# A change to a kernel

A Trainium2 kernel in Tile. Each change is traced through the code before it is run; then its result is given, and at the end why.

## The inputs

From the reference program:

~~~python
D_MODEL = 1024
BATCH = 1
SEQ = 1024
DEPTH = 2
CHUNK = 64
RW_HEAD_DIM = 64
RW_WIDTH = D_MODEL // 2
RW_HEADS = RW_WIDTH // RW_HEAD_DIM
DECAY_LORA = 64
AAA_LORA = 64
AT_HEAD_DIM = 64
AT_WIDTH = D_MODEL // 2
AT_HEADS = AT_WIDTH // AT_HEAD_DIM
LEFT_CHUNKS = 8
BAND_CHUNKS = LEFT_CHUNKS + 1
REL_CLIP = 2 * CHUNK
SG_CHUNK = 128
SG_WIDTH = D_MODEL
SG_GROUPS = 8
SG_GROUP_DIM = SG_WIDTH // SG_GROUPS
SHIFT_WIDTH = 3 * RW_WIDTH + DECAY_LORA + AAA_LORA
EVEN_IN = SHIFT_WIDTH + RW_WIDTH + 4 * AT_WIDTH
EVEN_MIX = RW_WIDTH + AT_WIDTH
ODD_IN = 3 * SG_WIDTH
RMS_EPS = 1e-6
LN_EPS = 1e-5
GN_EPS = 64e-5
NEG_INF = -1e30
kernel_name = "hybrid_rwkv7_chunkattn_gmlp_encoder"
_first_inputs = setup_inputs
_narrow_inputs = setup_inputs
~~~

The reference program's inputs, by name, type and shape:

~~~text
x: float32 [1, 1024, 1024]
norm_g: float32 [2, 1024]
w_in_e: float32 [1, 1024, 4224]
shift_mu: float32 [1, 1664]
rw_w0: float32 [1, 512]
rw_w2: float32 [1, 64, 512]
rw_a0: float32 [1, 512]
rw_a2: float32 [1, 64, 512]
rw_kk: float32 [1, 512]
rw_ka: float32 [1, 512]
rw_rk: float32 [1, 8, 64]
rw_lnx_g: float32 [1, 512]
rw_lnx_b: float32 [1, 512]
att_bias: float32 [1, 8, 257]
w_out_e: float32 [1, 1024, 1024]
w_in_o: float32 [1, 1024, 3072]
sg_ln_g: float32 [1, 1024]
sg_ln_b: float32 [1, 1024]
sg_w: float32 [1, 8, 128, 128]
sg_b: float32 [1, 8, 128]
w_out_o: float32 [1, 1024, 1024]
final_g: float32 [1024]
~~~

## The kernel

This version passes the check below. Parts that the changes do not touch are left out, as marked.

~~~python
from contextlib import ExitStack
import concourse.bass as bass
import concourse.tile as tile
from concourse import bass_utils, mybir
from concourse.masks import make_identity
from concourse._compat import with_exitstack
F32 = mybir.dt.float32
F32R = mybir.dt.float32r
I32 = mybir.dt.int32
BF16 = mybir.dt.bfloat16
AF = mybir.ActivationFunctionType
ALU = mybir.AluOpType
AX = mybir.AxisListType
PSUM = bass.MemoryType.PSUM
DRAM = bass.MemoryType.DRAM
P = 128
T = 1024
D = 1024
KO = 8
NPAIR = 4
C = 64
NPRE = 2
LEAD = 3
NEARLY = 3
FILLS = [6] * 8
QB = [96, 0, 0, 0]
QC = [[10, 10, 10]] * 4
W0SCALE = 0.6065306597126334
def f32(ap):
    return ap.bitcast(F32)
def rsqrt_small(nc, pool, out, v, tag):
    shp = list(v.shape)
    t = pool.tile(shp, F32, tag=tag, name="rsq_t")
    nc.vector.tensor_single_scalar(out.bitcast(I32), v.bitcast(I32), 1, op=ALU.arith_shift_right)
    nc.vector.tensor_scalar(out.bitcast(I32), out.bitcast(I32), -1, 0x5F3759DF, op0=ALU.mult, op1=ALU.add)
    if shp[1] == 1:
        h = pool.tile(shp, F32, tag=tag + "h", name="rsq_h")
        nc.vector.tensor_single_scalar(h, v, -0.5, op=ALU.mult)
    for _ in range(3):
        if shp[1] == 1:
            nc.vector.scalar_tensor_tensor(t, out, h, out, op0=ALU.mult, op1=ALU.mult)
        else:
            nc.vector.tensor_mul(t, out, out)
            nc.vector.scalar_tensor_tensor(t, t, -0.5, v, op0=ALU.mult, op1=ALU.mult)
        nc.vector.scalar_tensor_tensor(out, t, 1.5, out, op0=ALU.add, op1=ALU.mult)
@with_exitstack
def trunk_kernel(
    ctx, tc, x, norm_g, w_in_e, shift_mu, rw_w0, rw_w2, rw_a0, rw_a2, rw_kk, rw_ka, rw_rk,
    rw_lnx_g, rw_lnx_b, att_bias, w_out_e, w_in_o, sg_ln_g, sg_ln_b, sg_w, sg_b,
    w_out_o, final_g, out, dbg=None,
):
    nc = tc.nc
    x = x[0]
    out = out[0]
    cp = ctx.enter_context(tc.tile_pool(name="const", bufs=1))
    dr = ctx.enter_context(tc.tile_pool(name="dram", bufs=1, space=DRAM))
    xp = ctx.enter_context(tc.tile_pool(name="xn", bufs=1, side="right"))
    fl = ctx.enter_context(tc.tile_pool(name="fl", bufs=1, side="right"))
    ident = cp.tile([P, P], F32, name="ident")
    make_identity(nc, ident)
    gmask = cp.tile([P, P], F32, name="gmask")
    nc.vector.memset(gmask, 1.0)
    for r in range(2):
        for q in range(2):
            blk = gmask[64 * r:64 * r + 64, 64 * q:64 * q + 64]
            nc.gpsimd.affine_select(
                out=blk, in_=blk, compare_op=ALU.is_ge, fill=0.0,
                base=-1 if q == 0 else 0, pattern=[[1, 64]], channel_multiplier=-1)
    rows = [
        (norm_g.rearrange("a (r c) -> (a r) c", c=P), 16),
        (shift_mu.rearrange("a (r c) -> (a r) c", c=P), 13),
        (rw_w0.rearrange("a (r c) -> (a r) c", c=P), 4),
        (rw_a0.rearrange("a (r c) -> (a r) c", c=P), 4),
        (rw_kk.rearrange("a (r c) -> (a r) c", c=P), 4),
        (rw_ka.rearrange("a (r c) -> (a r) c", c=P), 4),
        (rw_rk.rearrange("a (r h) c -> (a r) (h c)", h=2), 4),
        (rw_lnx_g.rearrange("a (r c) -> (a r) c", c=P), 4),
        (rw_lnx_b.rearrange("a (r c) -> (a r) c", c=P), 4),
        (sg_ln_g.rearrange("a (r c) -> (a r) c", c=P), 8),
# ... lines 80 to 82 left out
    ca = pi.enter_context(tc.tile_pool(name="ca", bufs=1))
    p0_ = ExitStack()
    p0 = p0_.enter_context(tc.tile_pool(name="p0", bufs=1))
    prow = ca.tile([P, P], F32, name="prow")
    nc.vector.memset(prow, 0.0)
    bones = ca.tile([P, P], F32, name="bones")
# ... lines 89 to 91 left out
    smask = ca.tile([P, 8, 64], F32, name="smask")
# ... lines 93 to 99 left out
    def load_params():
        for (ap, n), o in zip(rows, offs):
            nc.sync.dma_start(prow[o:o + n, :], ap)
        nc.sync.dma_start(w2a2[0:64, :], rw_w2[0])
        nc.sync.dma_start(w2a2[64:128, :], rw_a2[0])
    par = cp.tile([P, nrow], F32, name="par")
    O_G, O_MU, O_W0, O_A0, O_KK, O_KA, O_RK, O_LG, O_LB, O_SG = offs
    def col(off, j):
        return par[:, off + j:off + j + 1]
    w2a2 = ca.tile([P, 512], F32, name="w2a2")
    omm = cp.tile([P, 13], F32, name="omm")
    hw0 = cp.tile([P, 4], F32, name="hw0")
    ha0 = cp.tile([P, 4], F32, name="ha0")
    hka = cp.tile([P, 4], F32, name="hka")
    oka = cp.tile([P, 4], F32, name="oka")
    hlg = cp.tile([P, 4], F32, name="hlg")
    hlb = cp.tile([P, 4], F32, name="hlb")
    rkb = ca.tile([P, 4, P], F32, name="rkb")
    def derive():
        nc.vector.tensor_scalar(omm, par[:, O_MU:O_MU + 13], -1.0, 1.0, op0=ALU.mult, op1=ALU.add)
        for dst, off in ((hw0, O_W0), (ha0, O_A0), (hka, O_KA), (hlg, O_LG), (hlb, O_LB)):
            nc.vector.tensor_single_scalar(dst, par[:, off:off + 4], 0.5, op=ALU.mult)
        nc.vector.tensor_scalar(oka, par[:, O_KA:O_KA + 4], -0.5, 1.0, op0=ALU.mult, op1=ALU.add)
        for p in range(4):
            nc.vector.tensor_scalar(rkb[:, p, :], bones, col(O_RK, p), 0.5, op0=ALU.mult, op1=ALU.mult)
    def dtile(name, shape):
        return dr.tile(shape, F32, name=name)
# ... lines 127 to 139 left out
    def load_w(wp, src, c0, n=P):
        wh = wp.tile([P, KO, n], F32R, tag="wh", name="wh", bufs=2)
        wl = wp.tile([P, KO, n], F32R, tag="wl", name="wl", bufs=2)
        src = src[:, c0:c0 + n].rearrange("(k p) c -> p k c", p=P)
        for i in range(2):
            ks = slice(4 * i, 4 * i + 4)
            raw = wp.tile([P, 4, n], F32, tag="wraw", name="wraw", bufs=2)
            nc.sync.dma_start(raw, src[:, ks])
            nc.scalar.copy(wh[:, ks], raw)
            nc.gpsimd.tensor_tensor(wl[:, ks], raw, f32(wh[:, ks]), op=ALU.subtract)
        return wh, wl
    def run(steps):
        for _ in steps:
            pass
    class Fill:
        def __init__(self):
            self.steps, self.mark, self.fresh = None, None, False
            self.order = mybir.DependencyInfo(mybir.DependencyClass.NoSync, mybir.DependencyReason.SCHED_ONLY)
        def pump(self, n, mark):
            self.mark, self.fresh = mark, True
            for _ in range(n):
                next(self.steps, None)
            self.mark = None
        def __call__(self, inst, start):
            if self.mark is not None and (self.fresh or start):
                tc.add_manual_dep(inst.ins, self.mark.ins.name, self.order, reason="issue order")
                self.fresh = False
    fill = Fill()
    def mm3_steps(ps, ah, al, bh, bl, nk=KO):
        for k in range(nk):
            fill(nc.tensor.matmul(ps, lhsT=ah(k), rhs=bh(k), start=(k == 0), stop=False), k == 0)
            yield
            fill(nc.tensor.matmul(ps, lhsT=ah(k), rhs=bl(k), start=False, stop=False), False)
            yield
            fill(nc.tensor.matmul(ps, lhsT=al(k), rhs=bh(k), start=False, stop=(k == nk - 1)), False)
            if k < nk - 1:
                yield
    def mm3(*args):
        run(mm3_steps(*args))
    xH = xp.tile([P, KO, T], F32R, tag="xH", name="xH")
    xL = xp.tile([P, KO, T], F32R, tag="xL", name="xL")
    pw = ExitStack()
    wp = pw.enter_context(tc.tile_pool(name="wts", bufs=2, side="right"))
    pa = ExitStack()
    ps_acc = pa.enter_context(tc.tile_pool(name="ps_acc", bufs=2, space=PSUM))
    pr = ExitStack()
    ps_m = pr.enter_context(tc.tile_pool(name="ps_m", bufs=2, space=PSUM))
    ps_zy = pr.enter_context(tc.tile_pool(name="ps_zy", bufs=1, space=PSUM))
    ps_u = pr.enter_context(tc.tile_pool(name="ps_u", bufs=1, space=PSUM))
    ps_s = pr.enter_context(tc.tile_pool(name="ps_s", bufs=1, space=PSUM))
    ps_x = pr.enter_context(tc.tile_pool(name="ps_x", bufs=1, space=PSUM))
    def rms_scale(pool, xt, dg):
        ssq = pool.tile([P, 1], F32, tag="ssq", name="ssq", bufs=3)
        rstd = pool.tile([P, 1], F32, tag="rstd", name="rstd", bufs=3)
        junk = pool.tile([P, D], BF16, tag="junk", name="junk", bufs=2)
        nc.scalar.activation(junk, xt, AF.Square, accum_out=ssq)
        nc.vector.tensor_scalar(ssq, ssq, 1.0 / D, 1e-6, op0=ALU.mult, op1=ALU.add)
        rsqrt_small(nc, pool, rstd, ssq, "rsq0")
        nc.vector.tensor_scalar_mul(dg, ident, rstd)
    def norm_t(pool, psp, tag, xts, goff, xH, xL, hf):
        dgs = []
        for i in range(4):
            dg = pool.tile([P, P], F32, tag="ndg", name="ndg", bufs=5)
# ... lines 203 to 205 left out
        for c in range(KO):
            pst = psp.tile([P, 4, P], F32, tag=tag, name="pst")
# ... lines 208 to 213 left out
    xt0 = [p0.tile([P, D], F32, tag="xt", name="xt", bufs=8) for _ in range(8)]
# ... lines 215 to 220 left out
    psp = ps_zy.tile([P, P], F32, tag="zy", name="psp")
# ... lines 222 to 227 left out
    def proj_cm(*args, **kw):
        run(proj_steps(*args, **kw))
    def proj_steps(src, c0, evac, w=None, step=512):
        wh, wl = w or load_w(wp, src, c0)
        for hf in range(2):
            ps = ps_acc.tile([P, 512], F32, tag="acc", name="acc")
            for o in range(0, 512, step):
                sl = slice(hf * 512 + o, hf * 512 + o + step)
                yield from mm3_steps(ps[:, o:o + step], lambda k: wh[:, k, :], lambda k: wl[:, k, :],
                                     lambda k: xH[:, k, sl], lambda k: xL[:, k, sl])
                if o + step < 512:
                    yield
            evac(ps, hf)
            yield
    pcs = cp.tile([P, 16, 4], F32, name="pcs")
    Sst = [cp.tile([P, 4, P], F32, name=f"S{i}") for i in range(2)]
    for i in range(2):
        nc.gpsimd.memset(Sst[i], 0.0)
    ra = pi.enter_context(tc.tile_pool(name="ra", bufs=2, reuse_waits="tile"))
    def shifted(dsts, j):
        prev = [None]
        def evac(ps, hf):
            tm = ra.tile([P, 513], F32, tag="tm", name="tm", bufs=2)
            nc.scalar.activation(tm[:, 1:513], ps, AF.Copy, scale=col(O_MU, j))
            if hf == 0:
                nc.gpsimd.memset(tm[:, 0:1], 0.0)
            else:
                nc.gpsimd.tensor_copy(tm[:, 0:1], prev[0][:, 512:513])
            prev[0] = tm
            nc.vector.scalar_tensor_tensor(
                dsts[hf], ps, omm[:, j:j + 1], tm[:, 0:512], op0=ALU.mult, op1=ALU.add)
        return evac
    def gate_evac(dst):
        def evac(ps, hf):
            th = fl.tile([P, 512], F32, tag="gt", name="th", bufs=3)
            nc.scalar.activation(th, ps, AF.Tanh, scale=0.5)
            gt = fl.tile([P, 512], F32, tag="gt", name="gt", bufs=3)
            nc.vector.scalar_tensor_tensor(gt, th, 1.0, ps, op0=ALU.add, op1=ALU.mult)
            nc.sync.dma_start(dst[:, hf * 512:hf * 512 + 512], gt)
        return evac
    wad = ra.tile([P, T], F32, tag="wad", name="wad", bufs=1)
    sh_wad = shifted([wad[:, 0:512], wad[:, 512:1024]], 12)
    def lora_evac(ps, hf):
        sh_wad(ps, hf)
        sl = slice(hf * 512, hf * 512 + 512)
        nc.scalar.activation(wad[0:64, sl], wad[0:64, sl], AF.Tanh)
    proj_cm(w_in_e[0], 1536, lora_evac, w_lora)
    BIG = 1e30
    sk = dr.tile([8, P, 512], F32, name="sk")
    rows_d = dr.tile([6, T], F32, name="rows_d")
    bQ_d = [dr.tile([P, 256], F32, name=f"bQ_d{h}") for h in range(8)]
    bT_d = [dr.tile([P, 256], F32, name=f"bT_d{h}") for h in range(8)]
    bTap = lambda h: bass.AP(sk.tensor, sk.offset + 128 + h * P * 512, [[511, P], [1, 256]])
    def att_tables():
        ab = ra.tile([8, 257], F32, tag="tb", name="ab", bufs=3)
        nc.sync.dma_start(ab, att_bias[0])
        ext = ra.tile([8, 384], F32, tag="tb", name="ext", bufs=3)
# ... lines 285 to 287 left out
        for h in range(8):
            bt_ = ra.tile([P, 256], F32, tag="tb", name="bt_", bufs=3)
# ... lines 290 to 292 left out
            pt = ps_u.tile([P, 256], F32, tag="uy", name="pt")
            nc.tensor.transpose(pt[:, 128:256], bt_[:, 0:128], ident)
            nc.tensor.transpose(pt[:, 0:128], bt_[:, 128:256], ident)
            bq_ = ra.tile([P, 256], F32, tag="tb", name="bq_", bufs=3)
            nc.scalar.copy(bq_, pt)
            nc.sync.dma_start(bQ_d[h], bq_)
        for i, (val, lo, hi) in enumerate([(0.0, 0, 0), (0.0, 0, 0), (1.0, 64, 128), (1.0, 0, 128),
                                           (1.0, 0, 128), (BIG, 0, 64)]):
            xf = ra.tile([1, 512], F32, tag="tb", name="xf", bufs=3)
            xr = ra.tile([1, 512], F32R, tag="tb", name="xr", bufs=3)
# ... lines 303 to 309 left out
    for p in range(NPAIR):
        rT = [ra.tile([P, 512], F32, tag="rT", name="rT", bufs=4) for _ in range(2)]
        kT = [ra.tile([P, 512], F32, tag="kT", name="kT", bufs=4) for _ in range(2)]
        vT = [ra.tile([P, 512], F32, tag="vT", name="vT", bufs=4) for _ in range(2)]
# ... lines 314 to 316 left out
        rs = ra.tile([P, T], F32, tag="rs", name="rs", bufs=1)
        for hf in range(2):
            sq = ra.tile([P, 512], F32, tag="sq", name="sq", bufs=2)
            nc.scalar.activation(sq, kT[hf], AF.Square, scale=col(O_KK, p))
            psn = ps_m.tile([P, 512], F32, tag="m", name="psn")
# ... lines 322 to 325 left out
        for hf in range(2):
# ... lines 327 to 329 left out
            psw = ps_m.tile([P, 512], F32, tag="m", name="psw")
            nc.tensor.matmul(psw, lhsT=w2a2[0:64, psl], rhs=wad[0:64, tsl], start=True, stop=True)
            lw = ra.tile([P, 512], F32, tag="lw", name="lw", bufs=2)
            nc.scalar.activation(lw, psw, AF.Tanh, scale=0.5, bias=hw0[:, p:p + 1])
            nc.vector.tensor_scalar(lw, lw, -0.5 * W0SCALE, -0.5 * W0SCALE, op0=ALU.mult, op1=ALU.add)
            cs = ra.tile([P, 512], F32, tag="cs", name="cs", bufs=2)
            nc.vector.tensor_tensor_scan(
                cs, smask.rearrange("p a b -> p (a b)"), lw, 0.0, op0=ALU.mult, op1=ALU.add)
            e1 = ra.tile([P, 8, 65], F32, tag="e1", name="e1", bufs=2)
            nc.gpsimd.memset(e1[:, :, 0:1], 1.0)
            nc.scalar.activation(e1[:, :, 1:65], c3(cs), AF.Exp)
            em = ra.tile([P, 512], F32, tag="em", name="em", bufs=2)
            nc.scalar.activation(em, cs, AF.Exp, scale=-1.0)
            nc.gpsimd.tensor_copy(pcs[:, 8 * hf:8 * hf + 8, p], e1[:, :, 64])
            psa = ps_m.tile([P, 512], F32, tag="m", name="psa")
            nc.tensor.matmul(psa, lhsT=w2a2[64:128, psl], rhs=wad[64:128, tsl], start=True, stop=True)
            ta = ra.tile([P, 512], F32, tag="ta", name="ta", bufs=2)
            nc.scalar.activation(ta, psa, AF.Tanh, scale=0.5, bias=ha0[:, p:p + 1])
            km = ra.tile([P, 512], F32, tag="km", name="km", bufs=2)
            nc.vector.tensor_scalar(km, ta, hka[:, p:p + 1], oka[:, p:p + 1], op0=ALU.mult, op1=ALU.add)
            nc.vector.tensor_scalar(ta, ta, 0.5, 0.5, op0=ALU.mult, op1=ALU.add)
            nc.gpsimd.tensor_tensor(km, km, k, op=ALU.mult)
            kn = ra.tile([P, 512], F32, tag="kn", name="kn", bufs=2)
            nc.vector.scalar_tensor_tensor(kn, k, col(O_KK, p), rs[:, tsl], op0=ALU.mult, op1=ALU.mult)
            ar = ra.tile([P, 8, P], F32, tag="ar", name="ar", bufs=2)
            bk = ra.tile([P, 8, P], F32, tag="bk", name="bk", bufs=2)
# ... lines 356 to 364 left out
            psb = ps_m.tile([P, 512], F32, tag="m", name="psb")
            nc.tensor.matmul(psb, lhsT=rkb[:, p, :], rhs=km, start=True, stop=True)
            b_ = ra.tile([P, 512], F32, tag="bv", name="bv", bufs=2)
# ... lines 368 to 370 left out
            psv = ps_m.tile([P, 512], F32, tag="m", name="psv")
            for i in range(4):
                nc.tensor.transpose(psv[:, i * P:(i + 1) * P], v[:, i * P:(i + 1) * P], ident)
            vt = ra.tile([P, 4, P], F32, tag="vt", name="vt", bufs=2)
# ... lines 375 to 381 left out
    re_ = pe.enter_context(tc.tile_pool(name="re", bufs=1, reuse_waits="tile"))
    rb = p2.enter_context(tc.tile_pool(name="rb", bufs=1, side="right", reuse_waits="tile"))
    quart = [dict() for _ in range(4)]
    def stage_a(q):
        d = quart[q]
        hf = q // 2
        d["ar"], d["g"], d["bt"], d["uv"] = [], [], [], []
        rq = (re_, rb)[q % 2]
        for cg in range(2):
            o = 4 * (q % 2) + 2 * cg
            uv = rq.tile([P, 2, 4, P], F32, tag="uv", name="uv", bufs=2)
            ar = rq.tile([P, 4, 2, P], F32, tag="ar", name="ar", bufs=2)
            bk = re_.tile([P, 4, 2, P], F32, tag="bk", name="bk", bufs=1)
            for p in range(NPAIR):
                nc.sync.dma_start(bk[:, p], bk_d[p][hf][:, o:o + 2, :])
                nc.sync.dma_start(ar[:, p], ar_d[p][hf][:, o:o + 2, :])
            for p in range(NPAIR):
                nc.sync.dma_start(
                    uv[64:128, :, p, :], v_d[p][hf].rearrange("(c s) n -> s c n", s=64)[:, o:o + 2, :])
            g = rq.tile([P, 4, 2, 2, P], F32, tag="G", name="G", bufs=2)
            bt = rq.tile([P, 4, 2, P], F32, tag="bt", name="bt", bufs=2)
            for pj in range(2):
                psg = [ps_m.tile([P, 4, P], F32, tag="m", name=f"psg{h}") for h in range(2)]
                for j in range(2):
                    for i in range(2):
                        for h in range(2):
                            hs = slice(64 * h, 64 * h + 64)
                            nc.tensor.matmul(psg[h][:, 2 * j + i], lhsT=bk[hs, 2 * pj + j, i, :],
                                             rhs=ar[hs, 2 * pj + j, i, :], start=True, stop=True)
                for h in range(2):
                    nc.vector.tensor_tensor(
                        g[:, 2 * pj:2 * pj + 2, :, h, :].rearrange("p j i t -> p (j i) t"), psg[h],
                        gmask.unsqueeze(1).to_broadcast([P, 4, P]), op=ALU.mult)
            d["g"].append(g)
            c0 = 4 * q + 2 * cg
            for i in range(2):
                nc.gpsimd.tensor_tensor(
                    bk[:, :, i, :], bk[:, :, i, :], pcs[:, c0 + i, :].unsqueeze(2).to_broadcast([P, 4, P]), op=ALU.mult)
            for pj in range(2):
                pst = ps_m.tile([P, 4, P], F32, tag="m", name="pst")
                for j in range(2):
                    for i in range(2):
                        nc.tensor.transpose(pst[:, 2 * j + i], bk[:, 2 * pj + j, i, :], ident)
                nc.scalar.copy(bt[:, 2 * pj:2 * pj + 2].rearrange("p j i t -> p (j i) t"), pst)
                psk = ps_m.tile([64, 2, 2, P], F32, tag="m", name="psk")
                for i in range(2):
                    for j in range(2):
                        for h in range(2):
                            hs = slice(64 * h, 64 * h + 64)
                            nc.tensor.matmul(psk[:, i, j, hs], lhsT=g[64:128, 2 * pj + j, i, h, 0:64],
                                             rhs=uv[64:128, i, 2 * pj + j, hs], start=True, stop=True)
                nc.scalar.copy(uv[0:64, :, 2 * pj:2 * pj + 2, :], psk)
            d["ar"].append(ar)
            d["bt"].append(bt)
            d["uv"].append(uv)
    def stage_b(q):
        d = quart[q]
        nd = dr.tile([2, 32, 32, 32], F32, tag="nd", name="nd", bufs=2)
        nd2 = dr.tile([2, 32, 32, 32], F32, tag="nd2", name="nd2", bufs=2)
        gvs = [g.rearrange("p j c h t -> p (j c h) t") for g in d["g"]]
        for pg in range(2):
            for b in range(2):
                blk = slice(32 * b, 32 * b + 32)
                mark = nc.sync.dma_start(nd[b, 16 * pg:16 * pg + 16].rearrange("q s t -> s q t"), gvs[pg][blk, :, blk])
        nb = re_.tile([P, 32, 32], F32, tag="nb", name="nb", bufs=1)
        nc.sync.dma_start(
            nb.rearrange("p a b -> p (a b)"),
            nd.rearrange("b q s t -> (b q) (s t)").unsqueeze(0).to_broadcast([2, 64, 1024]))
        nq = re_.tile([P, 16, 32], F32, tag="nq", name="nq", bufs=1)
        for m in range(2):
            (nc.gpsimd.tensor_copy if m else nc.scalar.copy)(
                nq[64 * m:64 * m + 64, :, :], nb[64 * m:64 * m + 64, m::2, :])
        tmp = re_.tile([P, 128], F32, tag="nbt", name="nbt", bufs=1)
        for s in range(1, 31):
            n = 31 - s
            k = (s - 1) // 2 + 1
            tv = tmp[:, 0:k * n].rearrange("p (a b) -> p a b", b=n)
            nc.vector.tensor_tensor(
                tv, nq[:, 0:k, s:s + 1].to_broadcast([P, k, n]),
                nb[:, s:s + 1, s + 1:32].to_broadcast([P, k, n]), op=ALU.mult)
            nc.vector.tensor_tensor(nq[:, 0:k, s + 1:32], nq[:, 0:k, s + 1:32], tv, op=ALU.add)
        for m in range(2):
            nc.gpsimd.memset(nq[64 * m:64 * m + 64, :, :].rearrange("p a b -> p (a b)")[:, m::34], 1.0)
            nc.sync.dma_start(
                nd2.rearrange("b q (i m) t -> m (b q) i t", m=2)[m], nq[64 * m:64 * m + 64, :, :])
        for pg in range(2):
            for b in range(2):
                blk = slice(32 * b, 32 * b + 32)
                nc.sync.dma_start(gvs[pg][blk, :, blk], nd2[b, 16 * pg:16 * pg + 16].rearrange("q s t -> s q t"))
        for pg in range(2):
            gv = gvs[pg]
            nt = re_.tile([64, 16, 32], F32, tag="nt", name="nt", bufs=1)
            nc.vector.transpose(nt[32:64, :, :].rearrange("p a b -> p (a b)"), gv[0:32, :, 32:64])
            nc.vector.transpose(nt[0:32, :, :].rearrange("p a b -> p (a b)"), gv[0:32, :, 0:32])
            psx = ps_x.tile([32, 512], F32, tag="x", name="psx")
            for i in range(16):
                nc.tensor.matmul(psx[:, 32 * i:32 * i + 32], lhsT=nt[32:64, i, :], rhs=gv[32:64, i, 32:64],
                                 start=True, stop=True)
            xs = re_.tile([32, 512], F32, tag="xs", name="xs", bufs=1)
            nc.scalar.copy(xs, psx)
            psx2 = ps_x.tile([32, 512], F32, tag="x", name="psx2")
            for i in range(16):
                nc.tensor.matmul(psx2[:, 32 * i:32 * i + 32], lhsT=nt[0:32, i, :], rhs=xs[:, 32 * i:32 * i + 32],
                                 start=True, stop=True)
            nc.scalar.copy(gv[0:32, :, 32:64], psx2.rearrange("p (a b) -> p a b", b=32))
        return mark
    def stage_c(q):
        d = quart[q]
        yt = [rb.tile([P, 512], F32, tag="yt", name="yt", bufs=3) for _ in range(2)]
        d["yt"] = yt
        ph = [(p, h, slice(64 * h, 64 * h + 64)) for p in range(NPAIR) for h in range(2)]
        for c in range(4):
            cc = 4 * q + c
            ci = c % 2
            ar, g, bt, uv = (d[n][c // 2] for n in ("ar", "g", "bt", "uv"))
            S, Sn = Sst[cc % 2], Sst[(cc + 1) % 2]
            nc.gpsimd.tensor_tensor(Sn, S, pcs[:, cc, :].unsqueeze(2).to_broadcast([P, 4, P]), op=ALU.mult)
            zy = ps_zy.tile([P, 4, P], F32, tag="zy", name="zy")
            for p in range(NPAIR):
                mark = nc.tensor.matmul(zy[:, p, :], lhsT=ar[:, p, ci, :], rhs=S[:, p, :],
                                        start=True, stop=True)
            fill.pump(QC[q][0], mark)
            z = rb.tile([64, 4, P], F32, tag="z", name="z", bufs=1)
            nc.vector.tensor_tensor(z, zy[0:64], uv[0:64, ci], op=ALU.add)
            yr = yt[c // 2][64 * (c % 2):64 * (c % 2) + 64, :]
            nc.scalar.copy(yr, zy[64:128].rearrange("p a b -> p (a b)"))
            uy = ps_u.tile([P, 4, P], F32, tag="uy", name="uy")
            for p, h, hs in ph:
                mark = nc.tensor.matmul(uy[0:64, p, hs], lhsT=g[0:64, p, ci, h, 0:64],
                                        rhs=z[:, p, hs], start=True, stop=True)
            fill.pump(QC[q][1], mark)
            nc.scalar.copy(uv[0:64, ci], uy[0:64])
            ss = ps_s.tile([P, 4, 64], F32, tag="ss", name="ss")
            for p, h, hs in ph:
                mark = nc.tensor.matmul(ss[hs, p, :], lhsT=bt[:, p, ci, hs], rhs=uv[:, ci, p, hs],
                                        start=True, stop=True)
            fill.pump(QC[q][2], mark)
            for h in range(2):
                hs = slice(64 * h, 64 * h + 64)
                nc.vector.tensor_tensor(Sn[hs, :, hs], ss[hs], Sn[hs, :, hs], op=ALU.add)
            for p, h, hs in ph:
                nc.tensor.matmul(uy[64:128, p, hs], lhsT=g[:, p, ci, h, 64:128],
                                 rhs=uv[:, ci, p, hs], start=True, stop=True)
            nc.vector.tensor_tensor(yr, uy[64:128].rearrange("p a b -> p (a b)"), yr, op=ALU.add)
    def stage_d(q):
        for a in range(2):
            yt = quart[q]["yt"][a]
            y3 = yt.rearrange("p (h n) -> p h n", n=64)
            st = rb.tile([P, 8], F32, tag="st", name="st", bufs=2)
            nc.vector.reduce_sum(st, y3, axis=AX.X)
            nc.vector.tensor_single_scalar(st, st, 1.0 / 64, op=ALU.mult)
            cen = rb.tile([P, 8, 64], F32, tag="cen", name="cen", bufs=2)
            nc.gpsimd.tensor_tensor(cen, y3, st.unsqueeze(2).to_broadcast([P, 8, 64]), op=ALU.subtract)
            sq = rb.tile([P, 8, 64], F32, tag="cen", name="sq", bufs=2)
            nc.scalar.activation(sq, cen, AF.Square)
            vr = rb.tile([P, 8], F32, tag="vr", name="vr", bufs=2)
            nc.vector.reduce_sum(vr, sq, axis=AX.X)
            nc.vector.tensor_scalar(vr, vr, 1.0 / 64, 64e-5, op0=ALU.mult, op1=ALU.add)
            rg = rb.tile([P, 8], F32, tag="rg", name="rg", bufs=2)
            rsqrt_small(nc, rb, rg, vr, "rsq1")
# ... lines 542 to 545 left out
            psy = ps_x.tile([P, 4, P], F32, tag="x", name="psy")
            for p in range(NPAIR):
                nc.tensor.transpose(psy[:, p], c4[:, p], ident)
            bv = rb.tile([P, 4, P], F32, tag="bv", name="bv", bufs=1)
            ga = rb.tile([P, 4, P], F32, tag="ga", name="ga", bufs=1)
            nc.sync.dma_start(bv, bv_d[:, :, tok].rearrange("a p t -> p a t"))
            nc.sync.dma_start(ga, ga_d[:, :, tok].rearrange("a p t -> p a t"))
            nc.vector.tensor_tensor(c4, psy, hlg.unsqueeze(2).to_broadcast([P, 4, P]), op=ALU.mult)
            nc.gpsimd.tensor_tensor(c4, c4, bv, op=ALU.add)
            nc.gpsimd.tensor_tensor(c4, c4, ga, op=ALU.mult)
            nc.sync.dma_start(ya_d[:, :, tok].rearrange("a p t -> p a t"), c4)
            if dbg is not None and "ya" in dbg:
                nc.sync.dma_start(dbg["ya"][:, tok].rearrange("(a p) t -> p a t", p=P), c4)
    def split_evac(dst, scale):
        def evac(ps, hf):
            sl = slice(hf * 512, hf * 512 + 512)
            h_ = fl.tile([P, 512], F32R, tag="gt", name="sh", bufs=3)
            l_ = fl.tile([P, 512], F32R, tag="gt", name="sl", bufs=3)
            nc.scalar.activation(h_, ps, AF.Copy, scale=scale)
            nc.vector.scalar_tensor_tensor(l_, ps, scale, f32(h_), op0=ALU.mult, op1=ALU.subtract)
            nc.sync.dma_start(dst[0][:, sl], f32(h_))
            nc.sync.dma_start(dst[1][:, sl], f32(l_))
        return evac
    def vb_evac(p):
        def evac(ps, hf):
            vs = fl.tile([P, 512], F32, tag="gt", name="vs", bufs=3)
            nc.scalar.activation(vs, ps, AF.Copy, scale=0.5)
            pv = ps_acc.tile([P, 4, P], F32, tag="acc", name="pv")
            for i in range(4):
                nc.tensor.transpose(pv[:, i], vs[:, i * P:(i + 1) * P], ident)
            vh = fl.tile([P, 4, P], F32R, tag="gt", name="vh", bufs=3)
            vl = fl.tile([P, 4, P], F32R, tag="gt", name="vl", bufs=3)
            nc.scalar.copy(vh, pv)
            nc.vector.tensor_tensor(vl, pv, f32(vh), op=ALU.subtract)
            for i, v_ in enumerate((vh, vl)):
                for h in range(2):
                    nc.sync.dma_start(
                        vb_d[2 * p + h][hf * 512:hf * 512 + 512, i].rearrange("(a t) d -> t a d", t=P),
                        f32(v_)[:, :, 64 * h:64 * h + 64])
        return evac
    def att_steps(p, step=512):
        for c0, evac, in ((2176, split_evac([q_d[0][p], q_d[1][p]], -0.125)),
                          (2688, split_evac([k_d[0][p], k_d[1][p]], 1.0)),
                          (3200, vb_evac(p)), (3712, gate_evac(gb_d[p]))):
            yield from proj_steps(w_in_e[0], c0 + p * P, evac, step=step)
    def early_steps():
        for p in range(NEARLY):
            yield from att_steps(p)
    fill.steps = early_steps()
    for p in range(NPAIR):
        proj_cm(w_in_e[0], 1664 + p * P, gate_evac(ga_d[p]), step=256)
    stage_a(0)
    fill.pump(QB[0], stage_b(0))
    stage_a(1)
    for q in range(3):
        stage_c(q)
        if q < 2:
            stage_a(q + 2)
        fill.pump(QB[q + 1], stage_b(q + 1))
        stage_d(q)
    pe.close()
    pb = ExitStack()
    al = pb.enter_context(tc.tile_pool(name="al", bufs=1, reuse_waits="tile"))
    heads = [dict() for _ in range(8)]
    def att_load(h):
        d = heads[h]
        p, hs = h // 2, slice(64 * (h % 2), 64 * (h % 2) + 64)
        ap_, nb_ = (al, 2) if h % 3 < 2 else (at, 1)
        bQ = al.tile([P, 256], F32, tag="bQ", name="bQ", bufs=2)
        bT = al.tile([P, 256], F32, tag="bT", name="bT", bufs=3)
        T1q = ap_.tile([67, T], F32R, tag="T1q", name="T1q", bufs=nb_)
        T2q = ap_.tile([P, T], F32R, tag="T2q", name="T2q", bufs=nb_)
        T1k = ap_.tile([67, T], F32R, tag="T1k", name="T1k", bufs=nb_)
        T2k = ap_.tile([P, T], F32R, tag="T2k", name="T2k", bufs=nb_)
        nc.sync.dma_start(f32(T1q[0:64, :]), q_d[0][p][hs, :])
        nc.sync.dma_start(f32(T1k[0:64, :]), k_d[0][p][hs, :])
        nc.sync.dma_start(f32(T2q[64:128, :]), q_d[0][p][hs, :])
        nc.sync.dma_start(f32(T2q[0:64, :]), q_d[1][p][hs, :])
        nc.sync.dma_start(f32(T2k[0:64, :]), k_d[0][p][hs, :])
        nc.sync.dma_start(f32(T2k[64:128, :]), k_d[1][p][hs, :])
        nc.sync.dma_start(f32(T1q[64:67, :]), rows_d[0:3, :])
        nc.sync.dma_start(f32(T1k[64:67, :]), rows_d[3:6, :])
        nc.sync.dma_start(bQ, bQ_d[h])
        nc.sync.dma_start(bT, bT_d[h])
        mr = al.tile([P, 2, 8], F32, tag="mr", name="mr", bufs=2)
        sm = al.tile([P, 2, 8], F32, tag="sm", name="sm", bufs=2)
        fm = al.tile([P, 8], F32, tag="fm", name="fm", bufs=2)
        junks = [al.tile([P, 384], BF16, tag="junk", name="junk", bufs=2) for _ in range(1)]
        vb = al.tile([P, 8, P], F32R, tag="vb", name="vb", bufs=2)
        nc.sync.dma_start(f32(vb), vb_d[h].rearrange("(a t) x d -> t a (x d)", t=P))
        d.update(T1q=T1q, T2q=T2q, T1k=T1k, T2k=T2k, vb=vb, bT=bT, bQ=bQ, mr=mr, sm=sm, fm=fm, junks=junks)
    for h in range(2):
        att_load(h)
    stage_c(3)
    stage_d(3)
    p2.close()
    pr.close()
    run(fill.steps)
    if dbg is not None and "stop" in dbg:
        return
    at = pb.enter_context(tc.tile_pool(name="at", bufs=1, reuse_waits="tile"))
    pq = ExitStack()
    ps_t = pq.enter_context(tc.tile_pool(name="ps_t", bufs=5, space=PSUM, reuse_waits="tile"))
    ps_po = pq.enter_context(tc.tile_pool(name="ps_po", bufs=1, space=PSUM, reuse_waits="tile"))
    def att_a(h):
        d = heads[h]
        if h > 1:
            att_load(h)
        p, hs = h // 2, slice(64 * (h % 2), 64 * (h % 2) + 64)
        T1q, T2q, T1k, T2k, vb, bQ, mr, sm, fm, junks = (
            d[n] for n in ("T1q", "T2q", "T1k", "T2k", "vb", "bQ", "mr", "sm", "fm", "junks"))
        junks = list(junks)
        nc.gpsimd.memset(sm, 0.0)
        for j in range(8):
            qs = slice(j * P, j * P + P)
            f0 = max(0, j - 4)
            nf = max(0, j - 1 - f0)
            init = 3.0e38
            if nf:
                sf = ps_t.tile([P, 384], F32, tag="s", name="sf")
                a = 0
                if j >= 4:
                    nc.tensor.matmul(sf[:, 0:P], lhsT=T1q[0:67, qs], rhs=T1k[0:67, f0 * P:f0 * P + P],
                                     start=True, stop=False)
                    nc.tensor.matmul(sf[:, 0:P], lhsT=T2q[:, qs], rhs=T2k[:, f0 * P:f0 * P + P],
                                     start=False, stop=True)
                    a = 1
                if nf > a:
                    ks = slice((f0 + a) * P, (f0 + nf) * P)
                    nc.tensor.matmul(sf[:, a * P:nf * P], lhsT=T1q[0:64, qs], rhs=T1k[0:64, ks],
                                     start=True, stop=False)
                    nc.tensor.matmul(sf[:, a * P:nf * P], lhsT=T2q[:, qs], rhs=T2k[:, ks],
                                     start=False, stop=True)
                init = fm[:, j:j + 1]
                nc.vector.tensor_reduce(init, sf[:, 0:nf * P], axis=AX.X, op=ALU.min)
            n0 = max(0, j - 1)
            nw = (j + 1 - n0) * P
            ks = slice(n0 * P, (j + 1) * P)
            sn = ps_t.tile([P, 256], F32, tag="s", name="sn")
            nc.tensor.matmul(sn[:, 0:nw], lhsT=T1q[0:64, qs], rhs=T1k[0:64, ks], start=True, stop=False)
            nc.tensor.matmul(sn[:, 0:nw], lhsT=T2q[:, qs], rhs=T2k[:, ks], start=False, stop=True)
            mj = mr[:, 0, j:j + 1]
            nc.vector.tensor_tensor_reduce(
                sn[:, 0:nw], sn[:, 0:nw], bQ[:, 256 - nw:256], 1.0, init,
                op0=ALU.add, op1=ALU.min, accum_out=mj)
            junk = junks.pop() if junks else at.tile([P, 384], BF16, tag="junk", name="junk", bufs=2)
            nc.scalar.activation(junk[:, 0:nw], sn[:, 0:nw], AF.Exp, bias=mj, scale=-1.0,
                                 accum_out=sm[:, 0, j:j + 1])
            if nf:
                nc.scalar.activation(junk[:, 0:nf * P], sf[:, 0:nf * P], AF.Exp, bias=mj, scale=-1.0,
                                     accum_out=sm[:, 1, j:j + 1])
            yield
        nc.vector.tensor_tensor(sm[:, 0], sm[:, 0], sm[:, 1], op=ALU.add)
        nc.vector.reciprocal(mr[:, 1], sm[:, 0])
        pt = ps_t.tile([16, P], F32, tag="s", name="ptm")
        nc.tensor.transpose(pt, mr.rearrange("p a b -> p (a b)"), ident)
        mh = at.tile([8, 2, P], F32R, tag="mh", name="mh", bufs=2)
        nc.scalar.activation(mh[:, 0, :], pt[0:8], AF.Copy, scale=-1.0)
        nc.vector.scalar_tensor_tensor(mh[:, 1, :], pt[0:8], -1.0, f32(mh[:, 0, :]), op0=ALU.mult, op1=ALU.subtract)
        rr = at.tile([16, P], F32, tag="rr", name="rr", bufs=2)
        nc.scalar.copy(rr, pt)
        md = dr.tile([2, 8, P], F32, tag="md", name="md", bufs=2)
        nc.sync.dma_start(md.rearrange("x q c -> q x c"), f32(mh))
        nc.sync.dma_start(f32(T1q[64:66, :]), md.rearrange("x j c -> x (j c)"))
        rd = dr.tile([8, P], F32, tag="rd", name="rd", bufs=3)
# ... lines 711 to 713 left out
    def att_b(h):
# ... lines 715 to 717 left out
        if hh == 0:
            d["yb"] = [at.tile([P, 512], F32, tag="yb", name="yb", bufs=3) for _ in range(2)]
        for half_ in range(2):
# ... lines 721 to 723 left out
            if hh == 1:
                gb = at.tile([P, 512], F32, tag="gb", name="gb", bufs=2)
                nc.sync.dma_start(gb, gb_d[p][:, tok])
                rc = at.tile([P, 512], F32, tag="rc", name="rc", bufs=2)
# ... lines 728 to 732 left out
            po = ps_po.tile([P, 512], F32, tag="po", name="po")
            groups = [[0], [1, 3], [2]] if half_ == 0 else [[4], [3], [2, 0], [1, 6], [5, 7]]
            for n, grp in enumerate(groups):
                st = ps_t.tile([P, 512], F32, tag="s", name="st")
                pf = at.tile([P, 512], F32, tag="pf", name="pf", bufs=2)
                ph = at.tile([P, 512], F32R, tag="ph", name="ph", bufs=3)
                pl = at.tile([P, 512], F32R, tag="pl", name="pl", bufs=2)
                o, near, outs = 0, [], []
                for kb in grp:
# ... lines 742 to 756 left out
                    if nn:
                        b0 = (lo - kb) * P
                        nc.vector.tensor_tensor(st[:, o:o + nn], st[:, o:o + nn], bT[:, b0:b0 + nn], op=ALU.add)
                    outs.append((kb, slice(o, o + w), slice((lo - q0) * P, (lo - q0) * P + w)))
                    o += w
                nc.scalar.activation(pf[:, 0:o], st[:, 0:o], AF.Exp, scale=-1.0)
                nc.vector.tensor_copy(ph[:, 0:o], pf[:, 0:o])
                nc.gpsimd.tensor_tensor(pl[:, 0:o], pf[:, 0:o], f32(ph[:, 0:o]), op=ALU.subtract)
                for i, (kb, is_, os_) in enumerate(outs):
                    nc.tensor.matmul(po[:, os_], lhsT=vb[:, kb], rhs=ph[:, is_], start=(n == 0), stop=False)
                for i, (kb, is_, os_) in enumerate(outs):
                    last = nc.tensor.matmul(po[:, os_], lhsT=vb[:, kb], rhs=pl[:, is_], start=False,
                                            stop=(n == len(groups) - 1 and i == len(outs) - 1))
                yield last
            lo_ = at.tile([64, 512], F32, tag="lo", name="lo", bufs=1)
            nc.scalar.copy(lo_, po[64:128, :])
            nc.vector.tensor_tensor(yb[64 * hh:64 * hh + 64, :], po[0:64, :], lo_, op=ALU.add)
            if hh == 1:
                nc.gpsimd.tensor_tensor(yb, yb, gb, op=ALU.mult)
                nc.sync.dma_start(yb_d[p][:, tok], yb)
                if dbg is not None and "yb" in dbg:
                    nc.sync.dma_start(dbg["yb"][p * P:(p + 1) * P, tok], yb)
    def place_wout(*pools):
        return ([t_[:, k] for t_ in pools[0::2] for k in range(t_.shape[1])],
                [t_[:, k] for t_ in pools[1::2] for k in range(t_.shape[1])])
    def load_wout(pool, src, k):
        raw = pool.tile([P, D], F32, tag="wraw", name="wraw", bufs=2)
        nc.sync.dma_start(raw, src[k * P:(k + 1) * P, :])
        nc.scalar.copy(WH[k], raw)
        (nc.vector if k % 2 else nc.gpsimd).tensor_tensor(WL[k], raw, f32(WH[k]), op=ALU.subtract)
    def out_steps(t, ps_o, src, k0, nk, resid, ht, hp):
        tok = slice(t * P, t * P + P)
        raw = op.tile([P, nk, P], F32, tag="yraw", name="yraw", bufs=2)
        nc.sync.dma_start(raw, src[:, :, tok].rearrange("k p c -> p k c"))
        yh = op.tile([P, nk, P], F32R, tag="yh", name="yh", bufs=2)
        yl = op.tile([P, nk, P], F32R, tag="yl", name="yl", bufs=2)
        nc.scalar.copy(yh, raw)
        nc.vector.tensor_tensor(yl, raw, f32(yh), op=ALU.subtract)
        for n in range(2):
            ns = slice(512 * n, 512 * n + 512)
            xt = hp.tile([P, 512], F32, tag="res", name="res", bufs=2)
            nc.sync.dma_start(xt, resid(t)[:, ns])
            ps = ps_o.tile([P, 512], F32, tag="acc", name="acc")
            yield from mm3_steps(ps, lambda k: yh[:, k, :], lambda k: yl[:, k, :],
                                 lambda k: WH[k0 + k][:, ns], lambda k: WL[k0 + k][:, ns], nk)
            ht[n] = xt if ht[n] is None else ht[n]
            nc.vector.tensor_tensor(ht[n], ps, xt, op=ALU.add)
            yield
    def out_proj(*args):
        run(out_steps(*args))
    po_ = ExitStack()
    def fill_steps():
        nonlocal WH, WL, op
        for p in range(NEARLY, NPAIR):
            yield from att_steps(p)
        pw.close()
        WH, WL = place_wout(xp.tile([P, KO, D], F32R, tag="xH", name="WH"),
                            xp.tile([P, KO, D], F32R, tag="xL", name="WL"))
        op = po_.enter_context(tc.tile_pool(name="op", bufs=1, side="right"))
        for c in range(4):
            load_wout(op, w_out_e[0], c)
        for t in range(8):
            ht = [None, None]
            yield from out_steps(t, ps_acc, ya_d, 0, 4, lambda t: x[t * P:(t + 1) * P, :], ht, op)
            for n in range(2):
                nc.sync.dma_start(hp_d[t][:, 512 * n:512 * n + 512], ht[n])
            if t < 4:
                load_wout(op, w_out_e[0], 4 + t)
    WH = WL = op = None
    fill.steps = fill_steps()
    def weave(b, a, lead, n):
        for _ in range(lead):
            next(a, None)
        for inst in b:
            fill.pump(n, inst)
            next(a, None)
        run(a)
    run(att_a(0))
    for h in range(8):
        weave(att_b(h), att_a(h + 1) if h < 7 else iter(()), LEAD, FILLS[h])
    run(fill.steps)
    pq.close()
    pb.close()
    if dbg is not None and "stop2" in dbg:
        return
    pc_ = ExitStack()
    xp2 = pc_.enter_context(tc.tile_pool(name="xn2", bufs=1, reuse_waits="tile"))
    xH2 = xp2.tile([P, KO, T], F32R, name="xH2")
    xL2 = xp2.tile([P, KO, T], F32R, name="xL2")
    with tc.tile_pool(name="oh", bufs=1, reuse_waits="tile") as oh, \
            tc.tile_pool(name="ps_ot", bufs=2, space=PSUM) as ps_ot:
        hts = []
        for t in range(8):
            ht = oh.tile([P, D], F32, tag="ht", name="ht", bufs=6)
            out_proj(t, ps_acc, yb_d, 4, 4, lambda t: hp_d[t], [ht[:, 0:512], ht[:, 512:1024]], oh)
            nc.sync.dma_start(h_d[t], ht)
            hts.append(ht)
            if t % 4 == 3:
                norm_t(oh, ps_ot, "m", hts[t - 3:], O_G + 8, xH2, xL2, t // 4)
    po_.close()
    pa.close()
    y2_d = dr.tile([KO, P, T], F32, name="y2_d")
    pl_ = ExitStack()
    lp = ctx.enter_context(tc.tile_pool(name="lp", bufs=1, side="right"))
    pv_ = ExitStack()
    wp = pv_.enter_context(tc.tile_pool(name="wts3", bufs=2, side="right"))
    ps_acc = pl_.enter_context(tc.tile_pool(name="ps_acc1", bufs=4, space=PSUM))
    ps_m = pl_.enter_context(tc.tile_pool(name="ps_m1", bufs=2, space=PSUM))
    v8t = xp.tile([P, 8, D], F32, tag="xH", name="v8t")
    misc = xp.tile([P, 6, 8, P], F32R, tag="xL", name="misc")
    wTh, wTl = misc[:, 4], misc[:, 5]
    Rb = lp.tile([P, 8, P], F32, name="Rb")
    hsg = cp.tile([P, 8], F32, name="hsg")
    v3 = v8t.rearrange("p t (g c) -> p t g c", c=P)
    sw, lb2, rr2, rs1, wT = v3[:, 0], v3[0:2, 1], v3[0:2, 2], v3[0:1, 3], v3[:, 4]
    nc.sync.dma_start(sw, sg_w[0].rearrange("g i j -> i g j"))
    for g2 in range(2):
        pst = ps_m.tile([P, 512], F32, tag="m", name="pst")
        for i in range(4):
            nc.tensor.transpose(pst[:, i * P:(i + 1) * P], sw[:, 4 * g2 + i, :], ident)
        nc.scalar.copy(wT[:, 4 * g2:4 * g2 + 4, :].rearrange("p a b -> p (a b)"), pst)
# ... lines 878 to 883 left out
    ones = lp.tile([P, 1], F32, name="ones")
    nc.vector.memset(ones, 1.0)
    for g2 in range(2):
        psr = ps_m.tile([1, 512], F32, tag="m", name="psr")
# ... lines 888 to 891 left out
    for g2 in range(2):
        psR = ps_m.tile([P, 4, P], F32, tag="m", name="psR")
# ... lines 894 to 899 left out
    sv = lp.tile([P, 4, 8], F32, name="sv")
    for c2 in range(2):
        ws = [load_w(wp, w_in_o[0], 1024 + 256 * cb, n=256) for cb in (2 * c2, 2 * c2 + 1)]
        for t4 in range(2):
            for i in range(2):
                cb = 2 * c2 + i
                wh, wl = ws[i]
                for t in range(4 * t4, 4 * t4 + 4):
                    ts_ = slice(t * P, t * P + P)
                    ps = ps_acc.tile([P, 256], F32, tag="acc", name="accv")
# ... lines 910 to 914 left out
    wo = ctx.enter_context(tc.tile_pool(name="wo", bufs=1, side="right", reuse_waits="tile"))
    pu_ = ExitStack()
    wp = pu_.enter_context(tc.tile_pool(name="wts4", bufs=2, side="right", reuse_waits="tile"))
    Wpre = [wo.tile([P, NPRE, D], F32R, name=n) for n in ("WHp", "WLp")]
    mu = lp.tile([P, 8], F32, name="mu")
    nc.vector.tensor_tensor(mu, sv[:, 0, :], sv[:, 1, :], op=ALU.add)
    nc.vector.tensor_tensor(mu, mu, sv[:, 2, :], op=ALU.add)
    nc.vector.tensor_tensor(mu, mu, sv[:, 3, :], op=ALU.add)
    nc.vector.tensor_single_scalar(mu, mu, -1.0 / D, op=ALU.mult)
    va = lp.tile([P, 8], F32, name="va")
    for t in range(8):
        junk = lp.tile([P, D], mybir.dt.bfloat16, tag="junk", name="junk", bufs=1)
        nc.scalar.activation(junk, v8[t], AF.Square, bias=mu[:, t:t + 1], accum_out=va[:, t:t + 1])
    nc.vector.tensor_scalar(va, va, 1.0 / D, 1e-5, op0=ALU.mult, op1=ALU.add)
    vr = lp.tile([P, 8], F32, name="vr")
    rsqrt_small(nc, lp, vr, va, "rsq2")
    for t in range(8):
        nc.vector.tensor_scalar(v8[t], v8[t], mu[:, t:t + 1], vr[:, t:t + 1], op0=ALU.add, op1=ALU.mult)
    for g in range(8):
        wu = load_w(wp, w_in_o[0], 128 * g)
# ... lines 935 to 939 left out
        for hf in range(2):
            sl = slice(hf * 512, hf * 512 + 512)
            pu = ps_acc.tile([P, 512], F32, tag="acc", name="accu")
            mm3(pu, lambda k: wu[0][:, k], lambda k: wu[1][:, k],
                lambda k: xH2[:, k, sl], lambda k: xL2[:, k, sl])
            y = lp.tile([P, 512], F32, tag="y", name="y", bufs=2)
            nc.scalar.activation(y, pu, AF.Gelu_apprx_tanh)
            pg = ps_acc.tile([P, 512], F32, tag="acc", name="accg")
            mm3(pg, lambda k: wg[0][:, k], lambda k: wg[1][:, k],
                lambda k: xH2[:, k, sl], lambda k: xL2[:, k, sl])
            th = lp.tile([P, 512], F32, tag="th", name="th", bufs=2)
            nc.scalar.activation(th, pg, AF.Tanh, scale=0.5)
            nc.vector.scalar_tensor_tensor(th, th, 1.0, pg, op0=ALU.add, op1=ALU.mult)
            nc.gpsimd.tensor_tensor(y, y, th, op=ALU.mult)
            psv = ps_m.tile([P, 4, P], F32, tag="m", name="psv")
# ... lines 955 to 959 left out
            s_ = lp.tile([P, 4, P], F32, tag="s_", name="s_", bufs=2)
            nc.vector.scalar_tensor_tensor(
                s_, psv, hsg[:, g:g + 1], Rb[:, g:g + 1, :].to_broadcast([P, 4, P]), op0=ALU.mult, op1=ALU.add)
            nc.vector.tensor_tensor(y, y, s_.rearrange("p a b -> p (a b)"), op=ALU.mult)
            nc.sync.dma_start(y2_d[g][:, sl], y)
        if g == 4:
            WH, WL = place_wout(*Wpre)
# ... lines 967 to 971 left out
    WH, WL = place_wout(*Wpre, xp.tile([P, KO, D], F32R, tag="xH", name="WH")[:, 0:KO - NPRE],
                        xp.tile([P, KO, D], F32R, tag="xL", name="WL")[:, 0:KO - NPRE])
    with tc.tile_pool(name="op1", bufs=1) as op, \
            tc.tile_pool(name="ps_o1", bufs=6, space=PSUM) as ps_o:
        fg = op.tile([P, D], F32, name="fg")
# ... lines 977 to 979 left out
        for t in range(8):
            ht = op.tile([P, D], F32, tag="ht", name="ht", bufs=4)
            out_proj(t, ps_o, y2_d, 0, 8, lambda t: h_d[t], [ht[:, 0:512], ht[:, 512:1024]], op)
            ssq = op.tile([P, 1], F32, tag="ssq", name="ssq", bufs=2)
            junk = op.tile([P, D], BF16, tag="junk", name="junk", bufs=2)
            nc.scalar.activation(junk, ht, AF.Square, accum_out=ssq)
            nc.vector.tensor_scalar(ssq, ssq, 1.0 / D, 1e-6, op0=ALU.mult, op1=ALU.add)
            rstd = op.tile([P, 1], F32, tag="rstd", name="rstd", bufs=2)
            rsqrt_small(nc, op, rstd, ssq, "rsq3")
            nc.vector.scalar_tensor_tensor(ht, ht, rstd, fg, op0=ALU.mult, op1=ALU.mult)
            nc.sync.dma_start(out[t * P:(t + 1) * P, :], ht)
_INS = ['x', 'norm_g', 'w_in_e', 'shift_mu', 'rw_w0', 'rw_w2', 'rw_a0', 'rw_a2', 'rw_kk', 'rw_ka', 'rw_rk',
        'rw_lnx_g', 'rw_lnx_b', 'att_bias', 'w_out_e', 'w_in_o', 'sg_ln_g', 'sg_ln_b', 'sg_w', 'sg_b', 'w_out_o', 'final_g']
_OUTS = [((1, 1024, 1024), 'float32')]
def kernel(**inputs):
# ... lines 995 to 1001 left out
    for name in _INS:
# ... lines 1003 to 1006 left out
        args.append(nc.dram_tensor(f"in_{name}_dram", a.shape, _mybir.dt.from_np(a.dtype), kind="ExternalInput").ap())
    for i, (shape, dtype) in enumerate(_OUTS):
        dt = _mybir.dt.from_np(_np.dtype(dtype))
        args.append(nc.dram_tensor(f"out_{i}_dram", shape, dt, kind="ExternalOutput").ap())
# ... lines 1011 to 1016 left out
~~~

## The check

Each version is built for the chip and then run in the instruction-level simulator with its race detector on. The run must end, and the outputs must be finite and agree with the reference within bounds. A version can fail by a data race, a semaphore race, a deadlock, NaN or inf, wrong values, a read of memory that it has not written, or a refusal by the build. The simulator fills memory that was never written with NaN and refuses most reads of bytes that still belong to an earlier tile. Tile gives a tile its slot at its first write; tiles of one tag take their slots in the order in which the code first writes them, while other ready work may be reordered; a deadlock over slots is found when the kernel is built.

## Change 1, to the kernel above

~~~diff
--- before.py
+++ after.py
@@ -21,7 +21,7 @@
 C = 64
 NPRE = 2
 LEAD = 3
-NEARLY = 3
+NEARLY = 2
 FILLS = [6] * 8
 QB = [96, 0, 0, 0]
 QC = [[10, 10, 10]] * 4
~~~

### Trace

1. The single hunk changes `NEARLY` from 3 to 2. It is read in `early_steps` (`range(NEARLY)`) and `fill_steps` (`range(NEARLY, NPAIR)`). Pair p=2 of `att_steps` moves from the first generator to the second. Touched: `q_d[*][2]`, `k_d[*][2]`, `vb_d[4]`, `vb_d[5]`, `gb_d[2]`, tags `wh`/`wl`/`wraw`, `acc`, `gt`, and the trace position of `pw.close()`, `WH`/`WL` and pool `op`.

2. Steps per pair. `mm3_steps` with nk=8 yields 3×7+2 = 23 times. With `step=512` the inner `o` loop runs once, and the yield after `evac` makes 24 per half. That is 48 per projection and 192 per pair. An `evac` is traced by the 24th `next` of its half.

3. Early phase. Pumps: `QB[0]` = 96, the other `QB` entries are 0, and `stage_c` gives 4 quarters × 4 chunks × 30 = 480. The total 576 equals 3×192, matching the old constant. Now 384 steps exist: 96 + 120 + 120 = 336 after `stage_c(1)`, ending 48 steps into `stage_c(2)`. Later pumps hit `next(self.steps, None)` on an exhausted generator and emit nothing. `self.mark = None` resets each time, so no dependency is added.

4. Early readers. `for h in range(2): att_load(h)` reads p = 0 and `vb_d[0]`, `vb_d[1]`, all written within steps 1–192. Those remain in `early_steps`.

5. Trace positions in the attention phase. `weave(att_b(h), att_a(h+1), LEAD, 6)` pumps 6 for each yield of `att_b`. Groups number 3 for `half_ == 0` and 5 for `half_ == 1`, so 8 yields give 48 steps per weave. `att_a(h+1)` begins with `if h > 1: att_load(h)`, traced at the first lead `next`, before any pump of weave h. Steps traced before `att_load(h+1)`: 48h. The loop bound of `half_` and `yield last` are printed; lines 715–756 are partly left out.

6. Calibration on the old code. Pair 3 filled steps 1–192. `att_load(6)` came at the start of weave 5, after 240 steps, so 48 steps of margin existed.

7. Are pair 2's buffers written before head 4 loads them? Pair 2 now fills steps 1–192. `att_load(4)` is traced at the start of weave 3, after 144 steps. The order in `att_steps` is q (1–48), k (49–96), vb (97–144), gate (145–192). `vb_evac` for hf=1 runs on the 144th `next`, the last pump of weave 2. So `q_d[*][2]`, `k_d[*][2]`, `vb_d[4]` and `vb_d[5]` are all written in trace order just in time, and Tile orders the loads behind them.

8. `gb_d[2]` is complete at step 192, the end of weave 3. It is read by `nc.sync.dma_start(gb, gb_d[p][:, tok])` with `hh == 1`, in `att_b(5)` from step 240 on. The write precedes the read.

9. Are pair 3's buffers written before head 6 loads them? Pair 3 fills steps 193–384: q 193–240, k 241–288, vb 289–336, gate 337–384. `att_load(6)` is traced at the start of weave 5, after 240 steps.
- `q_d[0][3]`, `q_d[1][3]`: both halves are written, the second on step 240.
- `nc.sync.dma_start(f32(T1k[0:64, :]), k_d[0][p][hs, :])` with p=3: the `split_evac` writes come at steps 264 and 288, after this read. The same holds for the two `T2k` loads.
- `nc.sync.dma_start(f32(vb), vb_d[h]...)` with h=6: the writes come at steps 312 and 336.
Dependencies follow the access history, so the later writes wait on these reads. The loads copy DRAM bytes that no printed line has written.

10. Later readers. `att_load(7)` comes after 288 steps: k is complete, but `vb_d[7]` is still unwritten. `att_b(7)` reads `gb_d[3]` for half 0 at step 336, while the write is at 360. For half 1 the read is at 354 and the write at 384.

11. What the unwritten bytes cause. The simulator fills them with NaN. These are first reads of the DRAM tiles, which `dtile` presumably creates in lines 127–139; those lines are left out. If the DMA is allowed, NaN enters `T1k` and `T2k`, and from there `sn`, `mj`, `sm`, `yb_d[3]`, `h` and `out`.

12. Remaining places. Eight weaves pump 384 steps, so `pw.close()`, `place_wout` and pool `op` move into `run(fill.steps)`. `WH` reuses tag `xH` after the last projection has read it, and no pool grows. Each `gt` and `acc` tile is consumed within its own `evac`, so no slot cycle appears.

13. Weighing. The first fault is certain on every schedule: `att_load(6)` reads `k_d[*][3]` and `vb_d[6]` before their writes. It is ordered, so it is not a race. The forecast is a read of never-written memory. A NaN report is the close alternative, since the fill would propagate to the output if the copy itself is not refused.

Verdict before the run: it reads memory that it has not written, or goes out of bounds (chance of passing: 2 in 100).

### Result

The version produced NaN or inf.

~~~text
NonfiniteError: kh_d3_145 has 65536 nan elements, 100%
~~~

## Trying a fix

Steps 9 and 10 found this fault: `kh_d3_145` is likely `k_d[0][3]`, and 65536 is the 64 by 1024 slice read by `att_load(6)`. A repair through `FILLS` alone must trace 336 steps within the 40 pumps of five weaves. Nine per pump gives 360; eight gives only 320.

~~~diff
--- before.py
+++ after.py
@@ -23,5 +23,5 @@
 LEAD = 3
 NEARLY = 2
-FILLS = [6] * 8
+FILLS = [9] * 8
 QB = [96, 0, 0, 0]
 QC = [[10, 10, 10]] * 4
~~~

Pair 3 finishes its k writes at step 288 and its vb writes at 336, before `att_load(6)` after 360. Its gate ends at 384, before `att_b(7)`. The eight weaves supply 576 steps: 384 for two pairs and 192 for `out_steps`, so that tail keeps its old fit. `pw.close()` and the `WH` placement move to weave 5, after the last projection. A slot or scheduling deadlock from the denser filling remains a small risk. Chance of passing: 91 in 100.

The patched version passed the check.

The run confirms that nine steps per pump cure the fault: every write of pair 3 that `att_load(6)` reads is traced first, 336 steps against 360. It was not run on a chip. Nothing of the change is given up. The order still rests on a count with 24 steps to spare, and no printed line guards it. That `kh_d3_145` is `k_d[0][3]` remains a guess at left-out lines.

## Why change 1 failed

Tile draws dependencies from the order in which the code traces accesses. A load traced before the write of its DRAM tile therefore does not wait for it; the later write waits for the load. The rule comes from the code's trace order and the result. Before the change, pair 3 was the only pair in `fill_steps` and ended at step 192, before the 240 of `att_load(6)`. A chip would be harmed too: the load is ordered ahead of the write and copies stale DRAM (not run).

The trace in hindsight. The forecast was right on the failure and its cause but not on the kind of report: step 13 and the verdict chose a read of unwritten memory, and the run reported NaN, which step 13 had named only as the alternative. Step 9 decided it. Step 5 rested on the `half_` loop of `att_b`, whose bound and yield are printed while parts of its body are left out. Step 11 guessed that `dtile` creates the tiles in left-out lines. The result settles the doubt of steps 11 and 13: the unwritten read was reported as NaN, on the DRAM tensor itself. The further early reads in steps 9 and 10 (`k_d[1][3]`, `vb_d[6]`, `vb_d[7]`, `gb_d[3]`) were not reported; in the patched version their writes are traced by steps 288, 336 and 384, ahead of those readers.

To carry over. When a constant moves producer work between generators that are pumped a fixed number of steps, count the steps traced before each load and compare with the step that writes the DRAM bytes it reads. Tile orders by trace order, so a read traced early gets unwritten bytes rather than waiting.
